# A change to a kernel

A Trainium2 kernel in raw Bass. Each change is traced through the code before it is run; then its result is given, and at the end why.

## The inputs

From the reference program:

~~~python
D_MODEL = 1024
BATCH = 1
SEQ = 512
DEPTH = 2
DEC_BATCH = 8
DEC_SEQ = 4
PAST_LEN = 256
PAGE_SIZE = 128
N_EVEN = (DEPTH + 1) // 2
N_ODD = DEPTH // 2
RET_HEADS = 4
RET_DK = 128
RET_DV = 128
RET_CHUNK = 128
RET_THETA = 10000.0
SG_GROUPS = 4
SG_CH = 128
SG_CHUNK = 128
RET_W = RET_HEADS * RET_DK
SG_W = SG_GROUPS * SG_CH
EVEN_IN = 4 * RET_W + 2 * SG_W
EVEN_OUT = RET_HEADS * RET_DV + SG_W
NSA_HEADS = 16
NSA_KV = 4
HEAD_DIM = D_MODEL // NSA_HEADS
NSA_REP = NSA_HEADS // NSA_KV
NSA_Q_W = NSA_HEADS * HEAD_DIM
NSA_KV_W = 6 * NSA_KV * HEAD_DIM
ODD_IN = NSA_Q_W + NSA_KV_W + 3 * NSA_HEADS
CMP_LEN = 32
CMP_STRIDE = 16
SEL_BLK = 64
SEL_TOPK = 16
SEL_QBLK = 64
WINDOW = 512
WIN_BLK = 128
ROPE_DIM = HEAD_DIM // 4
ROPE_THETA = 500000.0
ATTN_SCALE = HEAD_DIM ** -0.5
D_FF = ((8 * D_MODEL // 3 + 127) // 128) * 128
CONV_W = 3
EPS = 1e-6
NEG = -1e30
FORCE = 1e9
kernel_name = 'retnet_gmlp_nsa_convffn_hybrid_step'
~~~

The reference program's inputs, by name, type and shape:

~~~text
x_prompt: float32 [1, 512, 1024]
x_sample: float32 [8, 4, 1024]
state_ret: float32 [1, 8, 4, 128, 128]
cache_cmp: float32 [1, 20, 128, 2, 4, 64]
cache_sel: float32 [1, 20, 128, 2, 4, 64]
state_win: float32 [1, 8, 256, 2, 4, 64]
state_ffn: float32 [2, 8, 2, 5632]
page_table: int32 [8, 2]
norm_mix_pre: float32 [2, 1024]
norm_mix_post: float32 [2, 1024]
norm_ffn_pre: float32 [2, 1024]
norm_ffn_post: float32 [2, 1024]
e_w_in: float32 [1, 1024, 3072]
e_w_out: float32 [1, 1024, 1024]
e_sg_ln_g: float32 [1, 512]
e_sg_ln_b: float32 [1, 512]
e_sg_w: float32 [1, 4, 128, 128]
e_sg_b: float32 [1, 4, 128]
o_w_in: float32 [1, 1024, 2608]
o_w_out: float32 [1, 1024, 1024]
o_pe_k: float32 [1, 32, 64]
o_pe_v: float32 [1, 32, 64]
o_phi_k: float32 [1, 32, 64, 64]
o_phi_v: float32 [1, 32, 64, 64]
f_w_in: float32 [2, 1024, 5632]
f_conv_w: float32 [2, 3, 5632]
f_conv_b: float32 [2, 5632]
f_w_out: float32 [2, 2816, 1024]
~~~

## The kernel

This version passes the check below. Parts that the changes do not touch are left out, as marked.

~~~python
from contextlib import ExitStack
import numpy as np
import concourse.bass as bass
from concourse import mybir
F32 = mybir.dt.float32
F32R = mybir.dt.float32r
ALU = mybir.AluOpType
ACT = mybir.ActivationFunctionType
AX_X = mybir.AxisListType.X
P = 128
D = 1024
DC = D // P
SEQ, DB, DS = 512, 8, 4
NS = DB * DS
T = NS + SEQ
# ... lines 16 to 20 left out
FH = FF // P // 2
# ... lines 22 to 40 left out
def shape_constants():
# ... lines 42 to 72 left out
    c["ident"] = np.eye(P)
# ... lines 74 to 111 left out
UNITS = unit_plan()
# ... lines 113 to 118 left out
class Order:
    def __init__(self, eng, chain):
        self.eng, self.chain, self.count, self.last = eng, chain, {}, None
    def __call__(self, ins, sem=None):
        sem = self.chain if sem is None else sem
        self.count[id(sem)] = self.count.get(id(sem), 0) + 1
        ins.then_inc(sem, 1)
        self.last = (sem, self.count[id(sem)])
    def wait(self):
        self.eng.wait_ge(*self.last)
def build_program(nc, a, o):
    with ExitStack() as ctx:
        sems = {}
        def sem(name):
            if name not in sems:
                sems[name] = ctx.enter_context(nc.semaphore(name))
            return sems[name]
# ... lines 136 to 151 left out
        ident = sb("ident_sb", [P, P])
# ... lines 153 to 175 left out
        sqf = [conv[:, 0, 0:T], conv[:, 1, 0:T]]
        sqm_t = sb("sqm", [P, 2, T], at=R0 + DC * T * 4)
        sqm = [sqm_t[:, 0, :], sqm_t[:, 1, :]]
# ... lines 179 to 249 left out
        yout = sb("yout", [P, NT, D], at=R0 + DC * T * 4 + 64)
        gemm = [ctx.enter_context(nc.psum_tensor(f"gemm{n}", [P, 2, 512], F32)) for n in range(2)]
        misc = ctx.enter_context(nc.psum_tensor("misc", [P, 4, 512], F32))
        b4, b5, b6, b7 = (misc[:, n, :] for n in range(4))
        scratch = nc.dram_tensor("gate_scratch", (NS, 16, 3), F32).ap()
        def first_bank(c, t):
            return b7 if t == NT - 1 else gemm[(c + t) % 2][:, t // 2, :]
        def halves(ap):
            return ap.rearrange("p (a b) -> p a b", a=2)
        def by4(ap):
            return ap.rearrange("p (a b) -> p a b", a=4)
        raw_ready = [sem("raw_ready0"), sem("raw_ready1")]
        hi_ready, lo_ready = sem("hi_ready"), sem("lo_ready")
        gemm_done = sem("gemm_done")
        evacuated = [sem("evacuated0"), sem("evacuated1")]
        phase = sem("phase")
        h_hi, h_ready, ht_ready = sem("h_hi"), sem("h_ready"), sem("ht_ready")
        sq_ready, sq_used = sem("sq_ready"), sem("sq_used")
        root_ready, rec_ready, rstd_ready = sem("root_ready"), sem("rec_ready"), sem("rstd_ready")
        x_ready, y_scaled = sem("x_ready"), sem("y_scaled")
        pe_c, act_c, dve_c, pool_c = sem("pe_chain"), sem("act_chain"), sem("dve_chain"), sem("pool_chain")
        loads, x_in = sem("first_loads"), sem("x_in")
        consts = sem("consts_set")
        xt_turned, xt_ready, gain_ready = sem("xt_turned"), sem("xt_ready"), sem("gain_ready")
        phi_in, page_in = sem("phi_in"), [sem(f"page_in{n}") for n in range(4)]
        page_turned, page_ev, pe_in_land = sem("page_turned"), sem("page_ev"), sem("pe_in_land")
        pe_clear, paired, pe_turned, pe_ev, bias_ev = sem("pe_clear"), sem("paired"), sem("pe_turned"), sem("pe_ev"), sem("bias_ev")
        cmp_done, cmp_ev, vct_turned = sem("cmp_done"), sem("cmp_ev"), sem("vct_turned")
        e_in = sem("e_in")
        gate_turned, gate_ready, gates_s, gates_sev = sem("gate_turned"), sem("gate_ready"), sem("gates_s"), sem("gates_sev")
        ln_var, ln_root, svn_ready = sem("ln_var"), sem("ln_root"), sem("svn_ready")
        swapped, roped = sem("swapped"), sem("roped")
        k_turned, k_ready, in_done, in_ready, qd_ready = sem("k_turned"), sem("k_ready"), sem("in_done"), sem("in_ready"), sem("qd_ready")
        o_done, o_ev, st_done, st_ready = sem("o_done"), sem("o_ev"), sem("st_done"), sem("st_ready")
        s0_in = [sem("s0_in0"), sem("s0_in1")]
        ks_ready, ins_done, ins_ready, qds_ready = sem("ks_ready"), sem("ins_done"), sem("ins_ready"), sem("qds_ready")
        kns_turned, so_done, so_ev = sem("kns_turned"), sem("so_done"), sem("so_ev")
        s0_out, vb_ready, s0_done, s0_ready = sem("s0_out"), sem("vb_ready"), sem("s0_done"), sem("s0_ready")
        e_out = sem("e_out")
        hsq, hsum, hroot, hrec, hspread = sem("hsq"), sem("hsum"), sem("hroot"), sem("hrec"), sem("hspread")
        ret_ready, mixed, mix_ready = sem("ret_ready"), sem("mixed"), sem("mix_ready")
        rows_land, rows_turned, rows_ev = sem("rows_land"), sem("rows_turned"), sem("rows_ev")
        prev_set, tap0, conv_done, gelu_done = sem("prev_set"), sem("tap0"), sem("conv_done"), sem("gelu_done")
        gated_ready, act_hi, act_ready = sem("gated_ready"), sem("act_hi"), sem("act_ready")
        tail_set, tail_turned, tail_ev, rows_stored = sem("tail_set"), sem("tail_turned"), sem("tail_ev"), sem("rows_stored")
# ... lines 295 to 315 left out
        out_turned, out_ev, out_stored = sem("out_turned"), sem("out_ev"), sem("out_stored")
        RS = misc[:, 1:3, 0:TH]
        N_BAR = 4
        MIX_FIRST = (4, 5, 6, 7, 0, 1, 2, 3)
        block = ctx.enter_context(nc.Block())
        def meet(eng, order, n):
            order(eng.drain(), phase)
            if eng is nc.gpsimd:
                eng.wait_ge(phase, N_BAR * (n + 1))
        PAGES_AT = {3: (0,), 4: (1,), 5: (2,), 6: (3, 4), 7: (5, 6)}
        PAIRED_AT = ((), (0, 1), (2, 3, 4), (5, 6, 7))
        FILL_AFTER = [0, E_OUT, F0, O_IN, F1]
        NORM_GAIN = [0, 2, 4, 6, 1, 3, 5, 7]
        def heads_of(t, g):
            return qN[:, t, (g // 2) * 512:(g // 2) * 512 + 512].rearrange("p (r g d) -> p r g d", r=R, g=2)[:, :, g % 2, :]
        def sample_heads(z):
            j, g2 = z // 2, z % 2
            half = slice(64 * g2, 64 * g2 + 64)
            src = gemm[1][half, :, :].rearrange("p a (b j g r n) -> p (a b) j g r n", b=4, j=2, g=2, n=DS)
# ... lines 335 to 341 stand in the diff
        def masks_done(n):
            grp, w = n // 9, n % 9
            return 17 * grp + (2 * w + 1)
        def exps_done(n):
            grp, w = n // 9, n % 9
            return 16 * grp + 2 * w
        def on_vector(n):
            return n % 2 == 1
        TURNS = [(0, z) for z in range(R + 2)] + [(1, R), (1, R + 1)] + [(1, z) for z in range(R)]
        def unit_source(u):
            kind, layer, n, _ = UNITS[u]
            s = u % 2
            if kind == "odd_out":
                w = a["o_w_out"][0].rearrange("(j g r d) n -> j g d r n", j=2, g=2, r=R)
                for j in range(2):
                    for g2 in range(2):
                        yield (raw[64 * g2:64 * g2 + 64, s, 1024 * j:1024 * j + 1024].rearrange("p (r n) -> p r n", r=R),
                               w[j, g2, :, :, 256 * n:256 * n + 256])
            elif kind in ("even_in", "even_out"):
# ... lines 361 to 363 left out
                width = 48 if n == 10 else 256
                yield (raw[:, s, :].rearrange("p (k n) -> p k n", k=DC)[:, :, 0:width],
                       a["o_w_in"][0][:, 256 * n:256 * n + width].rearrange("(k p) n -> p k n", p=P))
        def unit_view(t, u):
            kind, _, n, _ = UNITS[u]
            if kind == "ffn_out":
                return t[:, u % 2, 0:FH * P]
            if kind == "odd_in" and n == 10:
                return t[:, u % 2, :].rearrange("p (k n) -> p k n", k=DC)[:, :, 0:48]
            return t[:, u % 2, :]
        landed, total = [], [0, 0]
        for u in range(len(UNITS)):
            total[u % 2] += 16 * {"ffn_in": 2, "odd_out": 4}.get(UNITS[u][0], 1)
            landed.append(total[u % 2])
        def load_rows(eng, b, landed_sem):
            for pg in range(NPG):
                page = eng.value_load(a["page_table"][b:b + 1, pg:pg + 1], min_val=0, max_val=N_POOL - 1)
                eng.dma_start(row_slot[b % 4][:, 0, pg, :], a["cache_sel"][0, page].rearrange("t z g d -> t (z g d)")).then_inc(landed_sem, 16)
            eng.dma_start(row_slot[b % 4][:, 1, :, :], a["state_win"][0, b].rearrange("(q t) z g d -> t q (z g d)", q=NPG)).then_inc(landed_sem, 16)
        @block.sync
        def _(sp):
            sp.dma_start(ident[:, :], a["ident"]).then_inc(x_in, 16)
            sp.dma_start(xin[0:NS, 0, :], a["x_sample"].rearrange("b s d -> (b s) d")).then_inc(x_in, 16)
            for n in range(2):
                sp.dma_start(xin[:, 1 + 2 * n:3 + 2 * n, :], a["x_prompt"][0][256 * n:256 * n + 256, :].rearrange("(t p) d -> p t d", p=P)).then_inc(x_in, 16)
            def load_unit(u):
                if u >= 2:
                    sp.wait_ge(lo_ready, u - 1)
                for dst, src in unit_source(u):
                    sp.dma_start(dst, src).then_inc(raw_ready[u % 2], 16)
            def load_ffn(layer):
                for half in range(2):
                    u0 = (F0 if layer == 0 else F1) + half * (FH + DC)
                    w_in = a["f_w_in"][layer].rearrange("(k p) (c n) -> p k c n", p=P, n=P)
                    w_out = a["f_w_out"][layer][half * FH * P:(half + 1) * FH * P, :].rearrange("(k p) (m n) -> p k m n", p=P, n=P)
                    def load_in(slot, i):
                        for ab in range(2):
                            sp.dma_start(raw[:, slot, :].rearrange("p (k n) -> p k n", k=DC)[:, :, P * ab:P * ab + P],
                                         w_in[:, :, i + (ab * 2 * FH + half * FH), :]).then_inc(raw_ready[slot], 16)
                    with sp.Fori(0, FH // 2) as t:
                        for z in range(2):
                            sp.wait_ge(lo_ready, t * 2 + (u0 + z - 1))
                            load_in((u0 + z) % 2, t * 2 + z)
                    u1 = u0 + FH
                    sp.wait_ge(lo_ready, u1 - 2)
                    load_in((u1 - 1) % 2, FH - 1)
                    with sp.Fori(0, DC // 2) as t:
                        for z in range(2):
                            slot = (u1 + z) % 2
                            sp.wait_ge(lo_ready, t * 2 + (u1 + z - 1))
                            sp.dma_start(raw[:, slot, 0:FH * P].rearrange("p (k n) -> p k n", k=FH),
                                         w_out[:, :, t * 2 + z, :]).then_inc(raw_ready[slot], 16)
            for u in range(F0):
                if u == E_OUT + 3:
                    sp.wait_ge(phase, 2 * N_BAR)
                    for z, phi in enumerate((phiK, phiV)):
                        src = a[("o_phi_k", "o_phi_v")[z]][0].rearrange("(t l) d e -> l d t e", l=2)
                        for l in range(2):
                            sp.dma_start(phi[64 * l:64 * l + 64, :, :], src[l]).then_inc(phi_in, 16)
# ... lines 423 to 426 left out
            for sem_ in qk_ev:
                sp.wait_ge(sem_, 6)
            for b in range(2):
                load_rows(sp, b, row_first[b])
# ... lines 431 to 433 left out
        def _(pe):
            order = Order(pe, pe_c)
            def turn(out, in_, sem_=None, k=P, base=0):
                ins = pe.transpose(out, in_, ident[base:base + k, base:base + k])
# ... lines 438 to 488 left out
                for k in range(DC):
                    pe.wait_ge(h_ready, DC * fill + k + 1)
                    for j in range(2):
                        at = k * 256 + j * P
                        wh, wl = wH[:, u % 2, at:at + P], wL[:, u % 2, at:at + P]
                        for part, (w, x) in enumerate(((wh, hH), (wh, hL), (wl, hH))):
                            for z in range(2):
                                ins = pe.matmul(gemm[(c + j) % 2][:, z, 0:TH], w, x[:, k, z * TH:(z + 1) * TH],
                                                start=(k == 0 and part == 0), stop=(k == DC - 1 and part == 2))
                        if k == DC - 1:
                            order(ins, gemm_done)
            def unit(u):
                pe.wait_ge(lo_ready, u + 1)
            def square_sum(n, m, sq):
                pe.wait_ge(sq_ready, DC * n + m + 1)
                if m == 0 and n:
                    pe.wait_ge(root_ready, n)
                for q in range(4):
# ... lines 507 to 518 stand in the diff
                turn(misc[:, 2, dc * NS:(dc + 1) * NS], xin[0:NS, 0, dc * P:(dc + 1) * P], xt_turned if dc == DC - 1 else None, k=NS)
            for dc in range(DC):
                if dc >= 2:
                    pe.wait_ge(xt_ready, dc - 1)
                for t in range(4):
                    turn(misc[:, 1 + 2 * (dc % 2), t * P:(t + 1) * P], xin[:, t + 1, dc * P:(dc + 1) * P], xt_turned if t == 3 else None)
                if dc:
                    square_sum(0, dc - 1, sqx)
            pe.wait_ge(loads, LOADS)
# ... lines 528 to 534 stand in the diff
            def retention_scores(c):
                lo, hi = chunk_cols(c)
                pe.wait_ge(roped, 8)
                if c:
                    pe.wait_ge(s0_ready, c)
                for h in range(RH):
                    turn(b4[:, h * P:(h + 1) * P], kT[:, h, lo:hi], k_turned if h == RH - 1 else None)
                for h in range(RH):
                    ins = pe.matmul(b5[:, h * P:(h + 1) * P], kT[:, h, lo:hi], qT[:, h, lo:hi], start=True, stop=True)
                order(ins, in_done)
            def retention_values(c):
                pe.wait_ge(in_ready, c + 1)
                pe.wait_ge(qd_ready, c + 1)
                pe.wait_ge(so_ev, c + 1)
                if c:
                    pe.wait_ge(st_ready, c)
                for h in range(RH):
                    ins = pe.matmul(b6[:, h * P:(h + 1) * P], vN[:, c + 1, h * P:(h + 1) * P], inner[:, h, :],
                                    start=True, stop=(c == 0))
# ... lines 554 to 557 left out
                for h in range(RH):
                    ins = pe.matmul(b7[:, h * P:(h + 1) * P], kN[:, h, :], vN[:, c + 1, h * P:(h + 1) * P], start=True, stop=True)
                order(ins, st_done)
            def sample_scores():
# ... lines 562 to 564 left out
                for h in range(RH):
                    ins = pe.matmul(b7[0:NS, h * NS:(h + 1) * NS], kT[:, h, 0:NS], qT[:, h, 0:NS], start=True, stop=True)
# ... lines 567 to 597 left out
            def gate_weights():
                pe.wait_ge(e_in, E_LOADS)
                for g in range(4):
                    turn(b7[:, g * P:(g + 1) * P], sgw[:, g, :], gate_turned if g == 3 else None)
# ... lines 602 to 651 left out
            def turn_pages(first):
                if first == DB * NPG - 2:
                    pe.wait_ge(pe_in_land, 32)
                    for z in range(2):
                        turn(b7[:, 16 * z:16 * z + CL // 2], pe_in[:, z, :], pe_turned, k=CL // 2)
# ... lines 657 to 662 left out
            def compress(z, l0, l1):
# ... lines 664 to 670 left out
                out = gemm[1][:, 0, 0:NBLK] if z else b7[:, 0:NBLK]
# ... lines 672 to 681 left out
                         rows_turned if i % 4 == 3 or i == FH - 1 else None)
            def project_out(first, fill, n):
                for i in range(4):
                    unit(first + i)
                    for j in range(2):
                        if fill:
                            for b in PAGES_AT.get(2 * i + j, ()):
                                turn_pages(2 * b)
                        feature_chunk(first + i, j, DC, hH, hL, fill if i == j == 0 else None, MIX_FIRST,
                                      part_of=(4 if fill and i == j == 0 else 0, None))
                        if 2 * i + j:
                            square_sum(n, 2 * i + j - 1, sqm)
                    if not fill and i == 2:
                        rows_in_turned(1)
                if not fill:
                    pe.wait_ge(rows_ev, 6)
                if fill:
                    turn_pages(DB * NPG - 2)
# ... lines 700 to 705 stand in the diff
                if e:
                    pe.wait_ge(tail_ev, e + 1)
                turn(b7[0:64, 0:P], tail[:, e % 2, :], tail_turned)
            def ffn_product(weight_slot, chunk, j, nk, xh, xl):
                width, (count, odd) = P if nk == FH else 256, chunk
                pe.wait_ge(evacuated[odd], count)
                for k in range(nk):
                    at = k * width + (j * P if width == 256 else 0)
                    wh, wl = wH[:, weight_slot, at:at + P], wL[:, weight_slot, at:at + P]
                    for part, (w, x) in enumerate(((wh, xh), (wh, xl), (wl, xh))):
                        for n in range(2):
                            ins = pe.matmul(gemm[odd][:, n, 0:TH], w, x[:, k, n * TH:(n + 1) * TH],
                                            start=(k == 0 and part == 0), stop=(k == nk - 1 and part == 2))
                ins.then_inc(gemm_done, 1)
            def ffn(layer, fill, n):
                first = F0 if layer == 0 else F1
                for half in range(2):
                    u0, e0 = first + half * (FH + DC), (2 * layer + half) * FH
# ... lines 724 to 739 left out
                    with pe.Fori(0, FH // 2) as t:
                        for z in range(2):
                            i = 1 + z
                            pe.wait_ge(lo_ready, t * 2 + (u0 + i + 1))
                            for j in range(2):
                                odd = (c0 + j) % 2
                                if j:
                                    pe.wait_ge(tail_set, t * 2 + (e0 + i))
                                    pe.wait_ge(tail_ev, t * 2 + (e0 + i))
                                ffn_product((u0 + i) % 2, (t * 2 + ((c0 + 2 * i + j) // 2), odd), j, DC, hH, hL)
                            turn(b7[0:64, 0:P], tail[:, (e0 + i - 1) % 2, :]).then_inc(tail_turned, 1)
                    e = e0 + FH - 1
                    u1, c1 = u0 + FH, c0 + 2 * FH
                    for m in range(2):
                        unit(u1 + m)
                        feature_chunk(u1 + m, 0, FH, aH, aL, act_from=None if m else e0)
                        if m == 0:
                            tail_turn(e)
                        elif half:
                            square_sum(n, 0, sqf)
                    with pe.Fori(0, DC // 2 - 1) as t:
                        for z in range(2):
                            m = 2 + z
                            pe.wait_ge(lo_ready, t * 2 + (u1 + m + 1))
                            ffn_product((u1 + m) % 2, (t + (c1 + m) // 2, (c1 + m) % 2), 0, FH, aH, aL)
                            if half:
                                pe.wait_ge(sq_ready, t * 2 + (DC * n + m))
                                for q in range(4):
                                    ins = pe.matmul(b4[32 * q:32 * q + 32, 0:TQ], mean_d[:, :],
# ... lines 769 to 774 stand in the diff
            for m in range(DC):
                square_sum(2, m, sqm)
                compress(0, 4 + 3 * m // 2, 4 + 3 * (m + 1) // 2)
            compress(1, 0, 4)
# ... lines 779 to 787 stand in the diff
                last = FIRST_CHUNK[O_IN + 2] - 1
                for c in (last - 1, last):
                    pe.wait_ge(evacuated[c % 2], c // 2 + 1)
                for z in range(4):
                    for t in range(4):
                        turn(misc[:, z, t * P:(t + 1) * P], kvN[:, t + 1, z * P:(z + 1) * P], cp_turned if t == 3 else None)
            def compress_prompt(z):
                pe.wait_ge(o_in, ODD_LOADS)
                pe.wait_ge(cp_ev, 4)
                for l in range(CL // 2):
                    for g2 in range(2):
                        ins = pe.matmul(b7[64 * g2:64 * g2 + 64, z * 2 * NCP:(z + 1) * 2 * NCP], (phiK2, phiV2)[z][:, l, :],
                                        cPT[:, z, l % 8, g2, :, l // 8:l // 8 + NCP], start=(l == 0), stop=(l == CL // 2 - 1))
                order(ins, cp_done)
            for n in range(11):
                u = O_IN + n
                unit(u)
                if UNITS[u][2] == 10:
                    feature_chunk(u, 0, DC, hH, hL, m=48)
                    c = FIRST_CHUNK[u]
                    pe.wait_ge(evacuated[c % 2], c // 2 + 1)
                    for t in range(NT):
                        turn(b5[:, 48 * t:48 * t + 48], gT[:, tile_start(t):tile_start(t) + P], g_turned if t == NT - 1 else None, k=48)
                elif n == 0:
                    first_tiles(u, 3)
                else:
                    for t in range(NT):
                        token_chunk(u, t)
                if n == 3:
                    turn_rows()
                elif n in (5, 7):
                    compress_prompt((n - 5) // 2)
                elif n == 8:
# ... lines 821 to 826 stand in the diff
            meet(pe, order, 3)
            def scores(n):
                j, qt, w, r, br = attention_unit(n)
                slot = gemm[n % 2]
                if n >= 2:
                    pe.wait_ge(masked, masks_done(n - 2))
                rows = slice(qt * P, (qt + 1) * P)
                if w == 0:
                    for r in range(R):
                        for g2 in range(2):
                            half = slice(64 * g2, 64 * g2 + 64)
                            ins = pe.matmul(slot[:, g2, r * NCP:(r + 1) * NCP], qTs[j][half, r, rows], kcP[half, j, :], start=True, stop=True)
                else:
                    keys = (qt + 1) * P
                    for g2 in range(2):
                        half = slice(64 * g2, 64 * g2 + 64)
                        ins = pe.matmul(slot[:, g2, 0:keys], qTs[j][half, r, rows], (ksT, kwT)[br][half, j, 0:keys], start=True, stop=True)
                order(ins, s_done)
            def turn_probs(n):
                _, qt, w, _, _ = attention_unit(n)
                pe.wait_ge(scaled, exps_done(n) + n // 9 + 1)
                if n:
                    pe.wait_ge(p_ev[(n - 1) % 2], (n - 1) // 2 + 1)
                for g2 in range(2):
                    if w == 0:
                        for r in range(R):
                            ins = turn(misc[0:NCP, g2, r * P:(r + 1) * P], pr[:, n % 4, g2, r * NCP:(r + 1) * NCP])
                    else:
                        for kt in range(qt + 1):
                            ins = turn(misc[:, g2, kt * P:(kt + 1) * P], pr[:, n % 4, g2, kt * P:(kt + 1) * P])
                order(ins, p_turned)
# ... lines 858 to 870 left out
                            g = 2 * j + g2
                            ins = pe.matmul(misc[64 * g2:64 * g2 + 64, 2 + grp % 2, r * P:(r + 1) * P],
                                            kvN[:, 1 + kt, (2 * br + 3) * 256 + g * HD:(2 * br + 3) * 256 + (g + 1) * HD],
                                            pT[:, n % 2, g2, kt * P:(kt + 1) * P], start=False, stop=(br == 1 and kt == qt), skip_group_check=True)
                order(ins, v_done)
            def turn_in(n):
                j, z = TURNS[n]
                bank = 2 + n % 2 if n < 6 else 3
                if n >= 6:
                    pe.wait_ge(qk_ev[(n - 1) % 2], (n - 1) // 2 + 1)
                elif n >= 2:
                    pe.wait_ge(qk_ev[n % 2], n // 2)
                for t in range(4):
                    if z < R:
                        src = qN[:, t + 1, (j * R + z) * P:(j * R + z + 1) * P]
                    else:
                        src = kvN[:, t + 1, (2 * (z - 3)) * 256 + j * P:(2 * (z - 3)) * 256 + (j + 1) * P]
                    turn(misc[:, bank, t * P:(t + 1) * P], src, qk_turned if t == 3 else None)
# ... lines 889 to 894 stand in the diff
                            pe.wait_ge(sem_, 3 + 3 * (n // 36))
# ... lines 896 to 903 stand in the diff
            def rows_turn(b):
                if b < 2:
                    pe.wait_ge(row_first[b], 48)
                else:
                    pe.wait_ge(row_in[b % 4], ROWS_AFTER + 48 * ((b - 2) // 4 + 1))
                for br in range(2):
                    n = 2 * b + br
                    if b:
                        pe.wait_ge(ks_ev, n - 1)
                    for j in range(2):
                        for pg in range(NPG):
                            ins = turn(misc[:, br, (2 * j + pg) * P:(2 * j + pg + 1) * P], row_slot[b % 4][:, br, pg, j * P:(j + 1) * P])
                    order(ins, ks_turned)
            def sample_scores(b):
                for br in range(2):
                    n = 2 * b + br
                    pe.wait_ge(ks_ev, n + 1)
                    if b:
# ... lines 922 to 962 left out
                if b == 0:
                    pe.wait_ge(z_ev, 1)
                pe.wait_ge(ps_ev, 2 * (b + 1))
                for br in range(2):
                    for kt in range(3):
                        k = P if kt < 2 else NS
                        for j in range(2):
                            if kt < 2:
                                v = row_slot[b % 4][:, br, kt, 256 + j * P:256 + (j + 1) * P]
                            else:
                                v = kvN[0:NS, 0, (2 * br + 3) * 256 + j * P:(2 * br + 3) * 256 + (j + 1) * P]
                            pe.matmul(misc[64 * j:64 * j + 64, 2, 3 * P:4 * P], pTs[0:k, br, kt, 64 * j:64 * j + 64], v,
                                      start=(br == 0 and kt == 0), stop=False, skip_group_check=True)
                for j in range(2):
                    ins = pe.matmul(misc[64 * j:64 * j + 64, 2, 3 * P:4 * P], cpTs[:, b, 64 * j:64 * j + 64], vcs[:, b, :],
                                    start=False, stop=True, skip_group_check=True)
                order(ins, os_done)
            turn_outputs(DB - 1)
# ... lines 981 to 989 stand in the diff
                for half in range(2):
                    n = 2 * m + half
                    if n >= 2:
                        pe.wait_ge(out_ev, n - 1)
                    tiles = (0, 1) if half == 0 else (2, 3, 4)
                    for z, t in enumerate(tiles):
                        w = NS if t == 0 else P
                        turn(misc[0:w, 3 * (n % 2), z * P:(z + 1) * P],
                             xT[:, m, tile_start(t):tile_start(t) + w], out_turned if z == len(tiles) - 1 else None)
        @block.scalar
        def _(act):
            order = Order(act, act_c)
            def activate(out, in_, func, sem_=None, **kw):
                order(act.activation(out, in_, func, **kw), sem_)
            def split_hi(u):
                if u >= LAST_UNIT:
                    return
                act.wait_ge(raw_ready[u % 2], landed[u])
# ... lines 1008 to 1010 left out
            def square(n, m, src, sq):
                if DC * n + m >= 2:
                    act.wait_ge(sq_used, DC * n + m - 1)
                activate(sq[m % 2], src, ACT.Square, sq_ready)
# ... lines 1015 to 1077 left out
            def take_pages(first):
                if first == DB * NPG - 2:
                    act.wait_ge(pe_clear, 2)
                    act.wait_ge(pe_turned, 2)
                    for g2 in range(2):
                        activate(cT[:, :, :, g2, 2 * DB, 0:2], b7[:, 0:32].rearrange("p (z h s) -> p z s h", z=2, h=2), ACT.Copy, pe_ev if g2 else None)
# ... lines 1084 to 1089 left out
            def take_blocks(z):
                ps = gemm[1][:, 0, :] if z else b7
# ... lines 1092 to 1102 left out
            def project_out(first, n):
                for i in range(4):
# ... lines 1105 to 1107 left out
                    for j in range(2):
# ... lines 1109 to 1114 left out
                        square(n, m, y[:, m, :], sqm)
# ... lines 1116 to 1120 left out
            def next_squares(n, post, sq):
                for m in range(DC):
                    act.wait_ge(x_ready, DC * post + m + 1)
                    square(n, m, xT[:, m, :], sq)
                root(n)
            def ffn(layer, n):
# ... lines 1127 to 1130 left out
                for half in range(2):
                    for i in range(FH):
                        u, e = first + half * (FH + DC) + i, (2 * layer + half) * FH + i
                        U = up[e % 2]
                        for j in range(2):
# ... lines 1136 to 1150 left out
                            if j == 0:
                                if u != F1:
                                    split_hi(u + 1)
                                if e == 0:
                                    act.wait_ge(vct_turned, 1)
                                    activate(vcs[:, :, :], misc[0:2 * NCS, 1:3, :].rearrange("p a (b e) -> p (a b) e", b=4), ACT.Copy, tail_ev)
# ... lines 1157 to 1164 left out
                    for m in range(DC):
# ... lines 1166 to 1170 left out
                        else:
                            act.wait_ge(evacuated[c % 2], c // 2 + 1)
                            square(n, m, y[:, m, :], sqf)
# ... lines 1174 to 1178 left out
            def tail_out(e, i, half, layer):
# ... lines 1180 to 1182 left out
                activate(rows_out[:, i * P:(i + 1) * P], b7[0:64, 0:P], ACT.Copy, tail_ev)
            project_out(E_OUT, 1)
            next_squares(2, 0, sqm)
# ... lines 1186 to 1188 left out
            next_squares(4, 1, sqf)
            norm_fill(2, 3)
            meet(act, order, 2)
            for n in range(11):
# ... lines 1193 to 1216 left out
                elif n in (5, 7):
                    z = (n - 5) // 2
                    act.wait_ge(cp_done, z + 1)
                    activate((kcP, vcPt)[z][:, :, :], b7[:, z * 2 * NCP:(z + 1) * 2 * NCP].rearrange("p (j m) -> p j m", j=2),
# ... lines 1221 to 1225 left out
            def exps(n):
                _, qt, w, _, _ = attention_unit(n)
                if w == 0:
                    act.wait_ge(c_sub, n // 9 + 1)
                    part = pr[:, n % 4, :, 0:R * NCP]
                    activate(part, part, ACT.Exp, c_exped, scale=SCALE)
                    return
                keys = (qt + 1) * P
                for g2 in range(2):
                    act.wait_ge(masked, masks_done(n) + g2 - 1)
                    part = pr[:, n % 4, g2, 0:keys]
                    activate(part, part, ACT.Exp, exped, bias=negmax[:, n % 4, g2:g2 + 1], scale=-1.0, accum_out=rsum[:, n % 4, g2:g2 + 1])
            def take_probs(n):
                if on_vector(n):
                    return
                _, qt, w, _, _ = attention_unit(n)
                act.wait_ge(p_turned, n + 1)
                if n >= 2:
                    act.wait_ge(v_done, n - 1)
                k, keys = (NCP, SEQ) if w == 0 else (P, (qt + 1) * P)
                activate(pT[0:k, n % 2, :, 0:keys], misc[0:k, 0:2, 0:keys], ACT.Copy, p_ev[0])
            def heads_hi(grp):
                j, qt, _, _, _ = attention_unit(9 * grp)
                act.wait_ge(v_done, 9 * (grp + 1))
                activate(hH[:, 4 * j:4 * j + 4, NS + qt * P:NS + (qt + 1) * P], misc[:, 2 + grp % 2, :].rearrange("p (c q) -> p c q", c=4), ACT.Copy, o_hi)
            def take_in(n):
                j, z = TURNS[n]
                act.wait_ge(qk_turned, n + 1)
                activate(qTs[j][:, z, :] if z < R else (ksT, kwT)[z - R][:, j, :], misc[:, 2 + n % 2 if n < 6 else 3, :], ACT.Copy, qk_ev[0])
            act.wait_ge(gemm_done, FIRST_CHUNK[O_OUT])
            for n in range(0, 6, 2):
# ... lines 1257 to 1268 stand in the diff
            def take_keys(b):
                for br in range(2):
                    n = 2 * b + br
                    act.wait_ge(ks_turned, n + 1)
                    if b >= 2:
                        act.wait_ge(ss_done, n - 3)
                    activate(kTs[:, b % 2, br, :, 0:PAST], misc[:, br, :].rearrange("p (j t) -> p j t", j=2), ACT.Copy, ks_ev)
            def sample_exps(b):
                for br in range(2):
                    n = 2 * b + br
                    act.wait_ge(s_masked, n + 1)
                    if b >= 2:
                        act.wait_ge(ps_turned, n - 3)
                    activate(prs[:, b % 2, br, :], sms[:, b % 2, br, :], ACT.Exp, s_exped, bias=nms[:, b, br:br + 1], scale=-1.0, accum_out=rss[:, b, br:br + 1])
            act.wait_ge(kn_turned, 1)
            for slot in range(2):
                activate(kTs[:, slot, :, :, PAST:KW], misc[:, 2, 0:4 * NS].rearrange("p (e j t) -> p e j t", e=2, j=2), ACT.Copy, kn_ev)
            take_keys(0)
# ... lines 1287 to 1308 left out
            next_squares(6, 2, sqm)
# ... lines 1310 to 1320 left out
        def _(dve):
# ... lines 1322 to 1370 left out
            def gate_weights():
                dve.wait_ge(gate_turned, 1)
                order(dve.tensor_tensor(wmT[:, :, :], by4(b7), tril[:, :].unsqueeze(1).to_broadcast([P, 4, P]), ALU.mult), gate_ready)
# ... lines 1374 to 1424 left out
            def retention_values(c):
# ... lines 1426 to 1429 left out
                if c == 0:
                    order(dve.tensor_copy(st[:, :, :], by4(b7)), st_ready)
                else:
                    for h in range(RH):
                        order(dve.scalar_tensor_tensor(st[:, h, :], st[:, h, :], float(GAMMA[h] ** P), b7[:, h * P:(h + 1) * P],
                                                       ALU.mult, ALU.add), st_ready if h == RH - 1 else None)
            def sample_scores():
# ... lines 1437 to 1440 left out
                order(dve.tensor_tensor(inner_s[:, :, :], b7[0:NS, 0:4 * NS].rearrange("p (h i) -> p h i", h=4), decs[:, :, :], ALU.mult), ins_ready)
# ... lines 1442 to 1598 left out
            def mask(n):
                _, qt, w, _, _ = attention_unit(n)
# ... lines 1601 to 1616 left out
            def normalise(n):
                j, qt, w, _, _ = attention_unit(n)
                if w:
                    dve.wait_ge(exped, exps_done(n))
                    order(dve.reciprocal(rscale[:, n % 4, :], rsum[:, n % 4, :]), recip_ready)
                    return
                grp = n // 9
                dve.wait_ge(c_exped, grp + 1)
                order(dve.tensor_reduce(crs[:, 0, :, :], pr[:, n % 4, :, 0:R * NCP].rearrange("p g (r m) -> p g r m", r=R), AX_X, ALU.add))
                order.wait()
                order(dve.reciprocal(crs[:, 1, :, :], crs[:, 0, :, :]))
                order.wait()
                if grp:
                    dve.wait_ge(scaled, 17 * (grp - 1) + 1)
                order(dve.scalar_tensor_tensor(crs[:, 2, :, :], crs[:, 1, :, :], cvalid[:, qt, 0:1], gN[:, qt + 1, 2 * j * R:2 * (j + 1) * R].rearrange("p (g r) -> p g r", g=2),
                                               ALU.mult, ALU.mult), c_factor)
            def take_probs(n):
                if not on_vector(n):
                    return
                _, qt, w, _, _ = attention_unit(n)
                dve.wait_ge(p_turned, n + 1)
                if n >= 2:
                    dve.wait_ge(v_done, n - 1)
                k, keys = (NCP, SEQ) if w == 0 else (P, (qt + 1) * P)
                order(dve.tensor_copy(pT[0:k, n % 2, :, 0:keys], misc[0:k, 0:2, 0:keys]), p_ev[1])
            def heads_lo(grp):
                j, qt, _, _, _ = attention_unit(9 * grp)
                dve.wait_ge(o_hi, grp + 1)
                cols = slice(NS + qt * P, NS + (qt + 1) * P)
                order(dve.tensor_tensor(hL[:, 4 * j:4 * j + 4, cols], misc[:, 2 + grp % 2, :].rearrange("p (c q) -> p c q", c=4),
                                        hH[:, 4 * j:4 * j + 4, cols].bitcast(F32), ALU.subtract), o_lo)
            def take_in(n):
                j, z = TURNS[n]
                dve.wait_ge(qk_turned, n + 1)
                order(dve.tensor_copy(qTs[j][:, z, :] if z < R else (ksT, kwT)[z - R][:, j, :], misc[:, 2 + n % 2 if n < 6 else 3, :]), qk_ev[1])
            dve.wait_ge(gemm_done, FIRST_CHUNK[O_OUT])
            for n in range(1, 6, 2):
                take_in(n)
# ... lines 1655 to 1668 stand in the diff
            dve.wait_ge(z_scored, 1)
            cpsum = gemm[0][:, 0, 0:DB * NCS].rearrange("p (b m) -> p b m", b=DB)
            order(dve.tensor_reduce(csm[:, :], cpsum, AX_X, ALU.max))
            order.wait()
            order(dve.tensor_tensor(css[:, :, :], cpsum, csm[:, :].unsqueeze(2).to_broadcast([P, DB, NCS]), ALU.subtract), z_sub)
            dve.wait_ge(z_exped, 1)
            order(dve.tensor_reduce(rss[:, :, 2], css[:, :, :], AX_X, ALU.add))
            order.wait()
            order(dve.reciprocal(rsc[:, :, 2], rss[:, :, 2]))
            order.wait()
            dve.wait_ge(gs_in, GS_LOADS)
            order(dve.tensor_tensor(rsc[:, :, 2], rsc[:, :, 2], gS[:, :, 0], ALU.mult))
            order.wait()
            order(dve.tensor_tensor(css[:, :, :], css[:, :, :], rsc[:, :, 2].unsqueeze(2).to_broadcast([P, DB, NCS]), ALU.mult))
            order.wait()
            for j in range(2):
                order(dve.tensor_tensor(cpb[:, :, j, :], css[:, :, :], pair_of[:, j, :].unsqueeze(1).to_broadcast([P, DB, NCS]), ALU.mult),
                      z_ready if j else None)
# ... lines 1687 to 1719 left out
        def _(pool):
# ... lines 1721 to 1774 left out
            def ffn(layer):
# ... lines 1776 to 1788 left out
                for half in range(2):
# ... lines 1790 to 1806 left out
                    pool.wait_ge(tail_ev, e + 2)
# ... lines 1808 to 1858 left out
            for n in range(N_UNITS):
# ... lines 1860 to 1913 left out
def kernel(**inputs):
# ... lines 1915 to 1926 left out
    return tuple(r.results[0][f"out_{name}"] for name, _ in OUTPUTS)
~~~

## The check

Each version is built for the chip and then run in the instruction-level simulator with its race detector on. The run must end, and the outputs must be finite and agree with the reference within bounds. A version can fail by a data race, a semaphore race, a deadlock, NaN or inf, wrong values, a read of memory that it has not written, or a refusal by the build. The simulator fills memory that was never written with NaN and refuses most reads of bytes that still belong to an earlier tile.

## Change 1, to the kernel above

~~~diff
--- before.py
+++ after.py
@@ -335,7 +335,7 @@
             def dst(h):
                 return h[half, 4 * j:4 * j + 4, 0:NS].rearrange("p r (b n) -> p r b n", b=DB)
             return dst, src[:, :, j, g2, 0:R, :].rearrange("p b r n -> p r b n")
-        N_UNITS, LAG = 72, 3
+        N_UNITS, LAG = 72, 4
         def attention_unit(n):
             grp, w = n // 9, n % 9
             return grp // 4, grp % 4, w, (w - 1) // 2, (w - 1) % 2
@@ -507,12 +507,24 @@
                     ins = pe.matmul(b4[32 * q:32 * q + 32, 0:TQ], mean_d[:, :], sq[m % 2][:, q * TQ:(q + 1) * TQ],
                                     start=(m == 0), stop=(m == DC - 1))
                 order(ins, sq_used)
+            def next_norm(n, sq):
+                stay_busy(12)
+                for m in range(DC):
+                    square_sum(n, m, sq)
+                    stay_busy(3 if m < DC - 1 else 6)
+                spread_rstd(n)
+                stay_busy(10)
             def spread_rstd(n):
                 pe.wait_ge(rec_ready, n + 1)
                 for q in range(4):
                     ins = pe.matmul(misc[:, 1 + q // 2, (q % 2) * TQ:(q % 2 + 1) * TQ], spread[:, q, :], rr[:, :],
                                     start=True, stop=True)
                 order(ins, rstd_ready)
+            def stay_busy(count):
+                for _ in range(count):
+                    pe.matmul(b7[:, 0:P], ident[:, :], ident[:, :], start=True, stop=True)
+            pe.wait_ge(x_in, 16)
+            stay_busy(14)
             pe.wait_ge(x_in, 64)
             pe.wait_ge(consts, 3)
             for dc in range(DC):
@@ -528,7 +540,9 @@
             for dc in range(DC):
                 turn(gemm[1][:, 0, dc * 8:(dc + 1) * 8], gin[:, dc * P:(dc + 1) * P], xt_turned if dc == DC - 1 else None, k=8)
             square_sum(0, DC - 1, sqx)
+            stay_busy(6)
             spread_rstd(0)
+            stay_busy(12)
             meet(pe, order, 0)
             def chunk_cols(c):
                 return (NS + P * c, NS + P * (c + 1))
@@ -700,6 +714,8 @@
                 square_sum(n, DC - 1, sqm)
                 if fill:
                     compress(0, 0, 2)
+                else:
+                    stay_busy(6)
                 spread_rstd(n)
             def tail_turn(e):
                 pe.wait_ge(tail_set, e + 1)
@@ -769,6 +785,8 @@
                                                     sqf[(m - 1) % 2][:, q * TQ:(q + 1) * TQ], start=False, stop=False)
                                 ins.then_inc(sq_used, 1)
                 square_sum(n, DC - 1, sqf)
+                pe.wait_ge(tail_ev, 4 * FH + 1 if layer else 2 * FH + 1)
+                stay_busy(6)
                 spread_rstd(n)
             project_out(E_OUT, 1, 1)
             compress(0, 2, 4)
@@ -779,9 +797,7 @@
             spread_rstd(2)
             compress(1, 4, CL // 2)
             ffn(0, 2, 3)
-            for m in range(DC):
-                square_sum(4, m, sqf)
-            spread_rstd(4)
+            next_norm(4, sqf)
             meet(pe, order, 2)
             def turn_rows():
                 pe.wait_ge(o_ropes, 1)
@@ -821,6 +837,7 @@
                     pe.wait_ge(cp_set, 2)
                     for j in range(2):
                         turn(b4[0:NCP, j * P:(j + 1) * P], vcPt[:, j, :], vp_turned if j else None)
+            stay_busy(8)
             pe.wait_ge(o_ropes, 7)
             for z in range(8):
                 turn(b4[:, z * NS:(z + 1) * NS], qN[0:NS, 0, z * P:(z + 1) * P], qs_turned if z == 7 else None, k=NS)
@@ -889,6 +906,8 @@
             for n in range(6):
                 turn_in(n)
             for n in range(N_UNITS + LAG + 1):
+                if LAG <= n < N_UNITS + LAG:
+                    turn_probs(n - LAG)
                 if n < N_UNITS:
                     if n % 36 == 0:
                         for sem_ in qk_ev:
@@ -896,8 +915,6 @@
                     scores(n)
                 if 1 <= n < 7:
                     turn_in(5 + n)
-                if LAG <= n < N_UNITS + LAG:
-                    turn_probs(n - LAG)
                 if n > LAG:
                     mix_values(n - LAG - 1)
             meet(pe, order, 4)
@@ -981,9 +998,7 @@
             meet(pe, order, 5)
             pe.wait_ge(o_lo, 8 + 4)
             project_out(O_OUT, None, 5)
-            for m in range(DC):
-                square_sum(6, m, sqm)
-            spread_rstd(6)
+            next_norm(6, sqm)
             ffn(1, 4, 7)
             for m in range(DC):
                 pe.wait_ge(x_ready, DC * FINAL_POST + m + 1)
@@ -1257,12 +1272,12 @@
                 take_in(n)
             act.wait_ge(cmp_rows_out, 16)
             for n in range(N_UNITS + LAG + 2):
-                if n < N_UNITS:
-                    exps(n)
+                if LAG <= n < N_UNITS + LAG:
+                    take_probs(n - LAG)
+                if 1 <= n <= N_UNITS:
+                    exps(n - 1)
                 if 1 <= n < 7 and n % 2:
                     take_in(5 + n)
-                if LAG <= n < N_UNITS + LAG:
-                    take_probs(n - LAG)
                 if n >= LAG + 10 and (n - LAG - 10) % 9 == 0:
                     heads_hi((n - LAG - 10) // 9)
             meet(act, order, 4)
@@ -1655,14 +1670,14 @@
             dve.wait_ge(b_in, BIN_LOADS)
             dve.wait_ge(cmp_rows_out, 16)
             for n in range(N_UNITS + LAG + 2):
+                if LAG <= n < N_UNITS + LAG:
+                    take_probs(n - LAG)
                 if n < N_UNITS:
                     mask(n)
                 if 1 <= n < 7 and n % 2 == 0:
                     take_in(5 + n)
-                if 1 <= n < N_UNITS + 1:
-                    normalise(n - 1)
-                if LAG <= n < N_UNITS + LAG:
-                    take_probs(n - LAG)
+                if 2 <= n < N_UNITS + 2:
+                    normalise(n - 2)
                 if n >= LAG + 10 and (n - LAG - 10) % 9 == 0:
                     heads_lo((n - LAG - 10) // 9)
             meet(dve, order, 4)
~~~

### Trace

1. Hunks, in order.
- `LAG` goes 3 → 4. It drives the PE, Activation and Vector attention loops, with `pr`, `negmax`, `rsum` and `rscale` indexed `n % 4`.
- New `next_norm` and `stay_busy`. The latter multiplies `ident` by `ident` into `b7[:, 0:P]` (misc bank 3), with no semaphore. `pe.wait_ge(x_in, 16)` and `stay_busy(14)` come at the PE's start.
- `stay_busy(6)` and `(12)` around `spread_rstd(0)`.
- `stay_busy(6)` in `project_out` when `fill` is empty.
- In `ffn`, a wait on `tail_ev` and then `stay_busy(6)`.
- `next_norm(4, sqf)` and `next_norm(6, sqm)` replace the plain loops.
- `stay_busy(8)` before the `o_ropes` 7 wait.
- PE: `turn_probs(n - LAG)` moves ahead of `scores(n)`.
- Activation: `take_probs` first, exps one trip later. Vector: `take_probs` first, normalise one trip later.

2. Operand legality. `ident` is an fp32 [128,128] SBUF tensor and the output is 128 fp32 columns, 512 bytes of one 2 KiB bank. PE reads SBUF and writes PSUM. `start=True` clears the written-bits of bank 3 in all quadrants, so an open accumulation there would be harmed. Square sums accumulate in `b4`, and `spread_rstd` writes banks 1 and 2. Neither is bank 3.

3. First read of `ident`. Who writes it, and what orders that before the new matmuls? SP issues, with no wait between them:
`sp.dma_start(ident[:, :], a["ident"]).then_inc(x_in, 16)`, then the `xin[0:NS, 0, :]` load on `x_in`, then two prompt loads on `x_in`. The sum is 16 + 16 + 32 = 64. The passing code waited only for 64, when every contributor had to be complete. The new line asks for 16.

4. Can 16 be reached without `ident`? The Trainium skill, in "DMA: Bandwidth & Descriptors", says each participating SDMA engine adds its own +1, DMAs sharing a semaphore can fill each other's count, and completion is not FIFO per issuing engine. With four transfers in flight, 15 increments from `ident` and one from the sample load already give 16 while one engine's share of `ident` is missing. The prompt loads can contribute too. No per-transfer semaphore exists, and no wait on SP separates the first issue from the second. So different increments can meet this wait, and the bytes it is meant to protect are then unordered with the matmul's reads. The issue order on SP does not close it.

5. Is there another earlier wait on PE that would protect it? The printed sequence goes from the function definitions straight to `pe.wait_ge(x_in, 16)`, and the 64 wait comes after `stay_busy(14)`. Lines 438 to 488 are left out, but they lie among the PE helper definitions, and none of the waits printed there runs before this one. The finding stands on the printed lines.

6. Bank 3 after the start. The x transposes use bank `1 + 2 * (dc % 2)`, so dc = 7 lands in bank 3. `square_sum(0, 7, sqx)` waits `sq_ready` 8 before `stay_busy(6)`. Whether that square follows the last evacuation of bank 3 lies in left-out lines. This stays open, without weight.

7. `tail_ev` counts. FH is 2816 / 128 / 2 = 11. One increment belongs to the vcs copy at e = 0, then one per tail. After layer 0 the last e is 21, giving 23 = 2·11 + 1. After layer 1, e is 43 and the count is 45 = 4·11 + 1. Both new waits equal the complete totals, so the last b7 reader is done before `stay_busy`. `next_norm(4)` inherits that.

8. `project_out` without fill: `pe.wait_ge(rows_ev, 6)` precedes. Row turns increment at i = 3, 7, 10, three per pass and six in two. b7's readers there are finished, and `next_norm(6)` follows with only banks 0 to 2 in use by the norm. For `stay_busy(8)`, the last printed b7 products are from `compress_prompt`; PE waits `cp_set` 2 at n = 8. The increment on that copy is partly left out, but its name and count fit the two copies out of b7.

9. Does LAG 4 deadlock? Trip 4: PE `turn_probs(0)` needs the scaled result of unit 0. Vector gives `normalise(0)` at trip 2, after `mask(2)`; `mask(2)` needs `scores(2)`, which PE issued at trip 2. Activation runs `exps(0)` at trip 1. None needs trip 4. Vector `take_probs(0)` at trip 4 precedes `mask(4)`, which reuses pr slot 0, and PE turns slot 0 before `scores(4)`.
Middle trip 40: `turn_probs(36)` needs `p_ev` of unit 35, taken at trip 39, and `normalise(36)`, at Vector trip 38, needs `exps(36)` at Activation trip 37, which needs `mask(36)` at 36. `take_probs(36)` needs `v_done` 35, the product of unit 34 at PE trip 39. No cycle.
Last: `turn_probs(71)` at 75, `mix_values(71)` at 76, and both loops end at 77; `exps(71)` is at 72 and `normalise(71)` at 73.

10. Four-deep slots: `rsum` slot 0 is rewritten by `exps(4)` at trip 5, after `mask(4)`, which follows `normalise(0)` on Vector. `rscale` slot 0 is rewritten at Vector trip 6, after `take_probs(0)` saw the turn of unit 0, itself behind `scaled`. Late input turns: `turn_in(7)` at PE trip 2 needs `take_in(6)`, Activation trip 1 after `exps(0)`, which needs only `mask(0)`. Bank 3 is first used by group 1 at PE trip 14, after `turn_in(11)` at trip 6. `heads_hi(0)` at trip 14 needs `v_done` 9, reached at PE trip 13. The Pool's loop order is left out.

11. Weighing. The attention rearrangement and later b7 fillers show no printed fault. The partial wait on `x_in` is the first new PE instruction, on a semaphore shared by four unordered DMAs. The detector is expected to object at that wait, before the data hazard on `ident` it entails. The forecast is a semaphore race, with a data race on `ident` as the next reading of the same fault.

Verdict before the run: it fails with a semaphore race (chance of passing: 14 in 100).

### Result

The version failed with a semaphore race.

~~~text
SemaphoreRace: PE (I-647) waits for semaphore $123 x_in >= 16, which can be met by SP (I-175) (incremented it to 16) and also by SP (I-178) (incremented it to 64): on hardware the wait may pass after either.
~~~

## Trying a fix

Steps 3 and 4 found this fault: PE (I-647) is the new `x_in` 16 wait, SP (I-175) the `ident` load, and SP (I-178) the last prompt load, reaching 64. One cure is to order the later loads after the first 16; an SP wait does this and keeps the total.

~~~diff
--- before.py
+++ after.py
@@ -384,4 +384,5 @@
         def _(sp):
             sp.dma_start(ident[:, :], a["ident"]).then_inc(x_in, 16)
+            sp.wait_ge(x_in, 16)
             sp.dma_start(xin[0:NS, 0, :], a["x_sample"].rearrange("b s d -> (b s) d")).then_inc(x_in, 16)
             for n in range(2):
~~~

With SP waiting, only the `ident` load can supply the first 16, and the other three increments are ordered after it. PE's wait is then exact, and `ident` is complete before `stay_busy(14)`. The total stays 64, so left-out waits on it keep their counts. The SP wait adds no cycle, since the load depends on nothing. The remaining risk is a hidden fault in the b7 fillers or the attention order, which rest on left-out evacuations and Pool lines. Chance of passing: 77 in 100.

The patched version passed the check.

The run confirms that the patch closes the race; the patched version was not run on a chip. It cures the fault but adds more order than needed: SP now waits for `ident` to land before it issues the sample and prompt loads, so their overlap with that load is given up. No run tested the other hunks alone.

## Why change 1 failed

The deciding rule is that of the Trainium skill, "DMA: Bandwidth & Descriptors": DMAs in flight on one semaphore fill each other's count. Before the change, PE waited only for the full total of all four loads, so no mix of completions could meet that wait early.

On a chip PE could read `ident` before all of it had landed. The printed `stay_busy` products go to `b7` with no consumer, so whether an output would suffer is not run and not shown; the wait itself gives no guarantee.

The trace in hindsight. The forecast before the first run was right, and steps 3 and 4 decided it. Steps 9 and 10 each hold a false clause: `on_vector(0)` is false, so Vector's `take_probs(0)` returns at once and orders nothing, and Activation takes unit 0. What guards slot 0 is that PE runs `turn_probs(0)`, which waits on `scaled`, before `scores(4)`, as step 9 also says. Unit 0 has w = 0, so it writes neither `rsum` nor `rscale`, and unit 4 is the first to write slot 0 of both. The forecast does not rest on these clauses.

Recounted: FH is 11, the `tail_ev` totals are 23 and 45, and the last turn, mix, exps and normalise trips are 75, 76, 72 and 73. The patched version keeps the changed `LAG`, loop order and fillers. Its pass settles, for the simulator only, the doubts in steps 6, 8 and 10, which rested on left-out lines about bank 3, the `cp_set` copy and the Pool loop. Step 5 also rested on left-out helper lines; the message bears out its conclusion.

To carry over. When a change adds an earlier, smaller wait on a semaphore that several unordered DMAs increment, check whether that value is the full total of all of them. If not, give the awaited transfer its own semaphore, or order every increment that the wait does not count after the wait or after the increments that it counts. The patch does the latter with a wait on the issuing engine, which gives up the overlap of the loads.
